# A change to a kernel

A Trainium2 kernel in Tile for eight cores. Each change is traced through the code before it is run; then its result is given, and at the end why.

## The inputs

From the reference program:

~~~python
D_MODEL = 1024
BATCH = 1
SEQ = 1024
DEPTH = 2
GRID_W = 64
CTX_LEN = 256
N_MIXERS = 3
N_HEADS = 16
N_KV_HEADS = 4
HEAD_DIM = D_MODEL // N_HEADS
Q_PER_KV = N_HEADS // N_KV_HEADS
QKV_DIM = (N_HEADS + 2 * N_KV_HEADS) * HEAD_DIM
ATTN_SCALE = HEAD_DIM ** -0.5
ROPE_THETA = 10000.0
BLOCK_Q = 128
WINDOW = 128
NA_WIN_H = 8
NA_WIN_W = 16
N_GROUPS = 4
EXPERTS_PER_GROUP = 8
N_EXPERTS = N_GROUPS * EXPERTS_PER_GROUP
TOP_K_IN_GROUP = 2
EXPERT_HIDDEN = D_MODEL // 2
MOE_BLOCK = 128
NORM_EPS = 1e-6
NEG_INF = -1e30
N_A_LAYERS = (DEPTH + N_MIXERS - 1) // N_MIXERS
N_B_LAYERS = (DEPTH + N_MIXERS - 2) // N_MIXERS
N_C_LAYERS = DEPTH // N_MIXERS
kernel_name = 'hybrid_dit_window_dense_natten_hmoe'
_drawn_inputs = setup_float32
def setup_float32(seed: int = 0) -> dict:
    key = jax.random.key(0)
    ks = jax.random.split(key, 24)
    def nrm(k, shape, s):
        return jax.random.normal(k, shape, jnp.float32) * s
    d, f, hd = D_MODEL, EXPERT_HIDDEN, N_HEADS * HEAD_DIM
    return {
        'x': nrm(ks[0], (BATCH, SEQ, d), 1.0),
        'c': nrm(ks[1], (BATCH, d), 1.0),
        'ctx': nrm(ks[2], (BATCH, CTX_LEN, d), 1.0),
        'c_ctx': nrm(ks[3], (d,), 1.0),
        'w_ada': nrm(ks[4], (DEPTH, d, 6 * d), 0.5 * d ** -0.5),
        'b_ada': nrm(ks[5], (DEPTH, 6 * d), 0.02),
        'g_attn': 1.0 + nrm(ks[6], (DEPTH, d), 0.05),
        'w_qkv': nrm(ks[7], (DEPTH, d, QKV_DIM), d ** -0.5),
        'w_o': nrm(ks[8], (DEPTH, hd, d), hd ** -0.5),
        'sink_a': nrm(ks[9], (N_A_LAYERS, N_HEADS), 1.0),
        'gq_b': 1.0 + nrm(ks[10], (N_B_LAYERS, HEAD_DIM), 0.05),
        'gk_b': 1.0 + nrm(ks[11], (N_B_LAYERS, HEAD_DIM), 0.05),
        'rpb_c': nrm(ks[12], (N_C_LAYERS, N_HEADS, 2 * NA_WIN_H - 1, 2 * NA_WIN_W - 1), 0.5),
        'g_ffn': 1.0 + nrm(ks[13], (DEPTH, d), 0.05),
        'w_group': nrm(ks[14], (DEPTH, d, N_GROUPS), d ** -0.5),
        'b_group': nrm(ks[15], (DEPTH, N_GROUPS), 0.01),
        'w_router': nrm(ks[16], (DEPTH, d, N_EXPERTS), d ** -0.5),
        'b_router': nrm(ks[17], (DEPTH, N_EXPERTS), 0.01),
        'w_gate': nrm(ks[18], (DEPTH, N_EXPERTS, d, f), d ** -0.5),
        'w_up': nrm(ks[19], (DEPTH, N_EXPERTS, d, f), d ** -0.5),
        'w_down': nrm(ks[20], (DEPTH, N_EXPERTS, f, d), f ** -0.5),
        'g_final': 1.0 + nrm(ks[21], (d,), 0.05),
    }
def setup_float32(seed=0):
    import zlib
    import numpy as np
    out = dict(_drawn_inputs(seed))
    spreads = {}
    factors = {'g_attn': 6.578,
     'sink_a': 8.0,
     'gq_b': 8.0,
     'gk_b': 8.0,
     'b_group': 8.0,
     'b_router': 6.091}
    for name, (base, spread) in spreads.items():
        noise = np.random.default_rng([zlib.crc32(name.encode()), seed]).standard_normal(out[name].shape)
        drawn = base * np.exp(spread * noise) if base else spread * noise
        out[name] = __import__('jax').numpy.asarray(drawn.astype(out[name].dtype))
    for name, factor in factors.items():
        out[name] = (out[name] * factor).astype(out[name].dtype)
    return out
def setup_inputs():
    return {k: jnp.asarray(v).astype(jnp.bfloat16) for k, v in setup_float32(0).items()}
~~~

## The kernel

This version passes the check below. Parts that the changes do not touch are left out, as marked.

~~~python
import numpy as np
import concourse.bass as bass
import concourse.tile as tile
from concourse import mybir
from concourse.mybir import ActivationFunctionType as AF, AluOpType as ALU, AxisListType as AX
dt = mybir.dt
BF, F16, F32, I32, U32 = dt.bfloat16, dt.float16, dt.float32, dt.int32, dt.uint32
RG = [list(range(8))]
CORES = ("core_a", "core_b", "hbm")
EPS = 1e-6
def input_shard_spec():
    return {
# ... lines 13 to 34 left out
        for half in range(2):
# ... lines 36 to 52 left out
def kernel(tc, ins, outs):
# ... lines 54 to 60 left out
    V, S, G, T = nc.vector, nc.scalar, nc.gpsimd, nc.tensor
    def bc(ap, n):
        return ap.unsqueeze(len(ap.shape)).broadcast_to([*ap.shape, n])
    def bcm(ap, n):
        return ap.unsqueeze(1).broadcast_to([ap.shape[0], n, *ap.shape[1:]])
# ... lines 66 to 69 left out
    P = es.enter_context(tc.sbuf_pool(name="P", bufs=1))
    PS = es.enter_context(tc.psum_pool(name="PS", bufs=1))
    DR = es.enter_context(tc.tile_pool(name="DR", bufs=1, space=bass.MemoryType.DRAM))
    def psA(name="psA", dtype=F32):
        return PS.tile([128, 512 if dtype == F32 else 1024], dtype, name=name, tag="A", bufs=3)
    def psB(name="psB", dtype=F32):
        return PS.tile([128, 512 if dtype == F32 else 1024], dtype, name=name, tag="B", bufs=3)
    def psC(name="psC", dtype=F32):
        return PS.tile([128, 512 if dtype == F32 else 1024], dtype, name=name, tag="C", bufs=2)
# ... lines 79 to 81 left out
    ident16 = P.tile([128, 128], F16, name="ident16")
    V.tensor_copy(ident16[:], identf[:])
    identb = P.tile([128, 128], BF, name="identb")
# ... lines 85 to 89 left out
    ones16 = P.tile([128, 128], F16, name="ones16")
# ... lines 91 to 100 left out
    iota_f = P.tile([128, 128], F32, name="iota_f")
    G.iota(iota_f[:], pattern=[[1, 128]], base=0, channel_multiplier=0, allow_small_or_imprecise_dtypes=True)
    iota16 = P.tile([128, 128], F16, name="iota16")
    V.tensor_copy(iota16[:], iota_f[:])
    pcol = P.tile([128, 1], F32, name="pcol")
# ... lines 106 to 110 left out
    rowsA = P.tile([44, 128], BF, name="rowsA")
    rowsB = P.tile([26, 128], BF, name="rowsB")
    dma = nc.sync.dma_start
    WE = P.tile([128, 5, 12288], BF, name="WE")
    wada = WE[:, 4].rearrange("p (l k f) -> p l k f", l=2, k=8)
# ... lines 116 to 119 left out
    xT = P.tile([128, 8, 160], F32, name="xT")
    modT = P.tile([128, 2, 48, 2], F32, name="modT")
    vecs = P.tile([128, 72], F32, name="vecs")
    GA = P.tile([128, 2, 2, 8, 2], F32, name="GA")
    gfin = vecs[:, 60:68]
    cosin = P.tile([128, 2, 128], F32, name="cosin")
    masks = P.tile([128, 4, 128], BF, name="masks")
    sinkb = P.tile([128, 16], BF, name="sinkb")
# ... lines 128 to 134 stand in the diff
    vdc = [DR.tile([256, 256], F16, name=f"vdc{l}") for l in range(2)]
    NTs = [1280, 1024]
    hfds = [DR.tile([NTs[l] + 128, 1024], BF, name=f"hfd{l}") for l in range(2)]
    d2s = [DR.tile([NTs[l] + 128, 1024], BF, name=f"d2_{l}") for l in range(2)]
# ... lines 139 to 145 left out
    def load_wo(l):
        w = ins["w_o"][l].rearrange("(k p) f -> p k f", p=128)
        for a in (0, 4):
            dma(out=wo_v[:, a:a + 4], in_=w[:, a:a + 4])
    def load_expert(l, e):
        dma(out=WE[:, e, 0:4096].rearrange("p (k f) -> p k f", k=8), in_=ins["w_gate"][l, e].rearrange("(k p) f -> p k f", p=128))
        dma(out=WE[:, e, 4096:8192].rearrange("p (k f) -> p k f", k=8), in_=ins["w_up"][l, e].rearrange("(k p) f -> p k f", p=128))
        dma(out=WE[:, e, 8192:12288].rearrange("p (k f) -> p k f", k=4), in_=ins["w_down"][l, e].rearrange("(k p) f -> p k f", p=128))
    def zero_fill(l):
# ... lines 155 to 160 stand in the diff
        dma(out=rowsA[0:8, :], in_=ins["c"][0].rearrange("(a b) -> a b", b=128))
# ... lines 162 to 172 stand in the diff
        dma(out=rowsB[16:24, :], in_=ins["g_final"][:].rearrange("(a b) -> a b", b=128))
        for hh in range(2):
            dma(out=rowsB[24:25, hh * 64:hh * 64 + 64], in_=ins["gq_b"][:, :])
            dma(out=rowsB[25:26, hh * 64:hh * 64 + 64], in_=ins["gk_b"][:, :])
        load_wqkv(0, 1)
        dma(out=masks[:], in_=mk_d[bass.ds(pid, 1)].rearrange("a p c t -> (a p) c t"))
        dma(out=wada[:, 1], in_=wad[1])
        for s in (0, 9):
            dma(out=kdl[s], in_=zt[:, 0:512].bitcast(F16))
            dma(out=vdl[s], in_=zt[:, 0:256].bitcast(F16))
# ... lines 183 to 219 stand in the diff
        V.tensor_copy(xT[:, :, 0:128], pt[:].rearrange("p (k t) -> p k t", t=128))
        pt2 = psC("pt_c", BF)
# ... lines 222 to 233 stand in the diff
        S.activation(ms[:, 0:n], ss[:, 0:n], AF.Ln, bias=epsc[:, 0:1], scale=1.0 / 1024)
        rs = W.tile([128, 160], F32, name="rs", tag="rs")
        S.activation(rs[:, 0:n], ms[:, 0:n], AF.Exp, scale=-0.5)
        return rs
    def norm_mod(W, l, j, n, out32, out16, dtype=BF):
# ... lines 239 to 241 left out
        dst = out16 if out32 is None else out32
        for hf in range(2):
            ks = slice(4 * hf, 4 * hf + 4)
# ... lines 245 to 254 left out
    def attention(l, after_kv):
        W = es2.enter_context(tc.sbuf_pool(name=f"AT{l}", bufs=1, reuse_waits="tile"))
        nT = 160
        e1 = ExitStack()
        W1 = e1.enter_context(tc.sbuf_pool(name=f"A1{l}", bufs=1, reuse_waits="tile"))
        wqkv = wq[l]
        hh16 = W1.tile([128, 8, 160], F16, name="hh16")
        if l == 0:
# ... lines 263 to 265 left out
            for hf in range(2):
                ks = slice(4 * hf, 4 * hf + 4)
# ... lines 268 to 317 left out
        if l == 0:
# ... lines 319 to 332 left out
            with tc.collective(replica_groups=RG, shared_outs=[kdl[:], kdc[:], vdl[:], vdc[0][:]], sems=1) as cc:
                (r,) = cc.sems
                inc = cc.remote_dma_broadcast_einops(kdl[1:9], kls[:].rearrange("p g t -> p (g t)"), remote_sem=r, repeat="R p f -> S R p f")
                inc += cc.remote_dma_broadcast_einops(kdc[:], kcs[:].rearrange("p g t -> p (g t)"), remote_sem=r, repeat="R p f -> S R p f")
                inc += cc.remote_dma_broadcast_einops(vdl[1:9], vsend[:, 0, :], remote_sem=r, repeat="R p f -> S R p f")
                inc += cc.remote_dma_broadcast_einops(vdc[0][:].rearrange("(r p) f -> r p f", p=32), vsend[0:32, 1, :], remote_sem=r, repeat="R p f -> S R p f")
                cc.wait_inc(r, inc, acquire=[kdl[:], kdc[:], vdl[:], vdc[0][:]])
            nkb = 5
            vt = W.tile([128, nkb, 4, 65], F16, name="vt")
# ... lines 342 to 345 left out
            K1c = W.tile([128, 4, 256], F16, name="K1c")
            K2c = W.tile([128, 4, 256], F16, name="K2c")
# ... lines 348 to 356 left out
        else:
# ... lines 358 to 366 left out
            nkb = 10
            vt = W.tile([128, nkb, 4, 65], F16, name="vt")
            G.memset(vt[:, :, :, 64:65], 1.0)
            proj_v()
            with tc.collective(replica_groups=RG, shared_outs=[kdst, vt[:, 0:8, :, 0:64], vdc[1][:]], sems=1) as cc:
                (r,) = cc.sems
                inc = cc.remote_dma_broadcast_einops(kdst.rearrange("p r g t -> p r (g t)"), ksend[:].rearrange("p g t -> p (g t)"), remote_sem=r, repeat="R p f -> S p R f")
                inc += cc.remote_dma_broadcast_einops(vdc[1][:].rearrange("(r p) f -> r p f", p=32), vsend[0:32, 1, :], remote_sem=r, repeat="R p f -> S R p f")
                inc += cc.remote_dma_broadcast_einops(vt[:, 0:8, :, 0:64], vsend[:, 0, :].rearrange("p (g d) -> p g d", d=64), remote_sem=r, repeat="R p g d -> S p R g d")
                cc.wait_inc(r, inc, acquire=[kdst, vt[:, 0:8, :, 0:64], vdc[1][:]])
        for j in range(2):
            dma(out=vt[:, nkb - 2 + j, :, 0:64], in_=vdc[l][j * 128:(j + 1) * 128, :].rearrange("p (g d) -> p g d", d=64))
        for grp in groups[1:]:
# ... lines 380 to 385 stand in the diff
            QP1 = W.tile([128, 16, 128], F16, name="QP1")
            QC1 = W.tile([128, 16, 32], F16, name="QC1")
            QC2 = W.tile([128, 16, 32], F16, name="QC2")
            Q2 = W.tile([128, 16, 128], F16, name="Q2")
            QP2 = W.tile([128, 16, 128], F16, name="QP2")
# ... lines 391 to 401 left out
        else:
            Q1 = W.tile([128, 16, 128], F16, name="Q1_1")
            QP1 = W.tile([128, 16, 128], F16, name="QP1_1")
# ... lines 405 to 410 left out
            kc1 = W.tile([128, 4, 256], F16, name="kc1")
            V.tensor_copy(kc1[:].rearrange("p g (r t) -> p g r t", t=32), kall[:, :, :, 128:160].rearrange("p r g t -> p g r t"))
        e1.close()
        W = es2.enter_context(tc.sbuf_pool(name=f"A2{l}", bufs=1, reuse_waits="tile"))
# ... lines 415 to 473 stand in the diff
                    ks = slice((kb - 3) * 128, (kb - 2) * 128)
                    k1 = K1[:, kb, g, :] if lat else K1c[:, g, ks]
                    k2 = K2[:, kb, g, :] if lat else K2c[:, g, ks]
                    T.matmul(st[:], k1, (Q1 if lat else QP1)[:, gs, :], start=True, stop=False)
# ... lines 478 to 485 left out
            op = psC("op")
            o3 = op[:, 0:260].rearrange("p (h d) -> p h d", d=65)
            for hh in range(4):
                for kb in range(nkb):
# ... lines 490 to 536 stand in the diff
            y3 = yp[:, 0:480].rearrange("p (c t) -> p c t", t=160)
            for m in ms_:
                for k in range(8):
                    T.matmul(y3[:, m - m0, 0:nq], wo_v[:, k, m * 128:(m + 1) * 128], oT[:, k, 0:nq], start=k == 0, stop=k == 7)
            for m in ms_:
# ... lines 542 to 548 stand in the diff
        NT = 8 * nT
        C = 10 if l == 0 else 8
        segs = [(0, 128), (128, 160)][:TT]
        hfd, d2 = hfds[l], d2s[l]
# ... lines 553 to 558 stand in the diff
            for k in range(8):
                T.transpose(tp[0:b - a, k * 128:(k + 1) * 128], hb[:, k, a:b], identb[:])
            V.tensor_copy(htok[0:b - a, t, 0:512], tp[0:b - a, 0:512])
            S.activation(htok[0:b - a, t, 512:1024], tp[0:b - a, 512:1024], AF.Copy)
        with tc.collective(replica_groups=RG, shared_outs=[hfd[0:NT]], sems=1) as cc:
            (r,) = cc.sems
            inc = cc.remote_dma_broadcast_einops(hfd[0:1024].rearrange("(r p) f -> r p f", p=128), htok[:, 0, :], remote_sem=r, repeat="R p f -> S R p f")
            if TT == 2:
                inc += cc.remote_dma_broadcast_einops(hfd[1024:1280].rearrange("(r p) f -> r p f", p=32), htok[0:32, 1, :], remote_sem=r, repeat="R p f -> S R p f")
            cc.wait_inc(r, inc, acquire=[hfd[0:NT]])
        L = W.tile([128, TT, 36], F32, name="L")
        V.memset(L[:], 0.0)
        lp = psC("lp")
# ... lines 572 to 578 stand in the diff
            return W.tile(shape, dtype, name=name)
        m4 = wt([128, TT], "m4")
        V.tensor_reduce(m4[:], L[:, :, 0:4], AX.X, ALU.max)
# ... lines 582 to 611 left out
        gs = W.tile([128, C, 4], F32, name="gs")
        gc = W.tile([32, 8, 4], F32, name="gc")
        with tc.collective(replica_groups=RG, shared_outs=[gs[:, 0:8]] + [gc[:]] * (TT - 1), sems=1) as cc:
            (r,) = cc.sems
            inc = cc.remote_dma_broadcast_einops(gs[:, 0:8], gw[:, 0, :], remote_sem=r, rearrange="R p (S e) -> S p R e", sizes={"e": 4})
            if TT == 2:
                inc += cc.remote_dma_broadcast_einops(gc[:], gw[0:32, 1, :], remote_sem=r, rearrange="R p (S e) -> S p R e", sizes={"e": 4})
            cc.wait_inc(r, inc, acquire=[gs[:, 0:8]] + [gc[:]] * (TT - 1))
# ... lines 620 to 627 left out
        for c in range(C - 1):
            T.matmul(p3[:, c + 1:C, :], ones16[0:128, 0:128], bcm(M16[:, c, :], C - 1 - c), start=False, stop=c == C - 2)
        cp = psC("cp")
        for c in range(C):
# ... lines 632 to 654 stand in the diff
        pos = wt([128, C, 4], "pos")
        V.tensor_copy(pos[:], p3)
        far = wt([128, C, 4], "far")
        V.tensor_scalar(far[:], M16[:], -5000.0, 5000.0, op0=ALU.mult, op1=ALU.add)
        pst = wt([128, C, 4], "pst")
        V.tensor_tensor(pst[:], pos[:], far[:], op=ALU.add)
# ... lines 661 to 667 stand in the diff
        V.tensor_scalar(lowm[:], pst[:], 128.0, 10000.0, op0=ALU.is_lt, op1=ALU.mult)
        V.tensor_tensor(pov[:], pov[:], lowm[:], op=ALU.add)
# ... lines 670 to 679 stand in the diff
            oh = U.tile([128, C, 128], F16, name="oh", tag="oh", bufs=2)
            V.tensor_tensor(oh[:], bc(ps16[:, :, e], 128), bcm(iota16[:], C), op=ALU.is_equal)
            return slots(oh, lambda c: tw[:, c, e, :], U, nm)
        def lookup_float(bsc, U, nm):
            u = lambda shape, name, d=F32: U.tile(shape, d, name=name, tag=name)
            sel = u([128, 4], "sel")
            lt = u([128, 5], "lt")
            V.memset(lt[:, 4:5], 0.0)
            V.memset(lt[:, 0:1], 1.0)
            V.tensor_scalar(lt[:, 1:4], ob[:, 1:4], bsc, None, op0=ALU.is_le)
            V.tensor_tensor(sel[:], lt[:, 0:4], lt[:, 1:5], op=ALU.subtract)
            pr = u([128, C, 4], "pr")
            pf = u([128, C], "pf")
            V.tensor_tensor(pr[:], pov[:], bcm(sel[:], C), op=ALU.mult)
# ... lines 694 to 776 stand in the diff
            ffn(lookup_float(bcur[:], WBk, "x"), er, WBk)
            V.tensor_scalar(bcur[:], bcur[:], 1.0, None, op0=ALU.add)
        eb.close()
        W = es2.enter_context(tc.sbuf_pool(name=f"MC{l}", bufs=1, reuse_waits="tile"))
        rc = W.tile([128, TT, 8, 1024], BF, name="rc")
        rcs = [rc[0:b - a, t] for t, (a, b) in enumerate(segs)]
        with tc.collective(replica_groups=RG, shared_outs=rcs, sems=1) as cc:
            (r,) = cc.sems
            inc = 0
            for t, (a, b) in enumerate(segs):
                src = d2[8 * a:8 * b].rearrange("(s p) f -> s p f", p=b - a)
                inc += cc.remote_dma_broadcast_einops(rcs[t], src, remote_sem=r, rearrange="R S p f -> S p R f")
            cc.wait_inc(r, inc, acquire=rcs)
        for m0 in (0, 3, 6):
            ms_ = range(m0, min(m0 + 3, 8))
            yp = psB("yc")
            y3 = yp[:, 0:480].rearrange("p (c t) -> p c t", t=160)
            for m in ms_:
                for t, (a, b) in enumerate(segs):
                    for s in range(8):
                        T.matmul(y3[:, m - m0, a:b], rc[0:b - a, t, s, m * 128:(m + 1) * 128], identb[0:b - a, 0:b - a], start=s == 0, stop=s == 7)
            for m in ms_:
# ... lines 799 to 816 stand in the diff
                load_expert(l, e)
            zero_fill(l)
        attention(l, after_kv)
# ... lines 820 to 826 left out
    with tc.sbuf_pool(name="FIN", bufs=1, reuse_waits="tile") as W:
# ... lines 828 to 830 left out
        hb = W.tile([128, 8, 128], BF, name="hbfin")
        V.tensor_tensor(hb[:], h[:], bc(gfin, 128), op=ALU.mult)
        tp = psC("tp_f", BF)
# ... lines 834 to 838 left out
        with tc.collective(replica_groups=RG, shared_outs=[fa[:]], sems=1) as cc:
            (r,) = cc.sems
            inc = cc.remote_dma_broadcast_einops(fa[:], fo[:], remote_sem=r, repeat="R p f -> S p R f")
            cc.wait_inc(r, inc, acquire=[fa[:]])
        dma(out=out[0].rearrange("(r p) f -> p r f", p=128), in_=fa[:])
    es.close()
~~~

## The check

Each version is built for the chip and then run in the instruction-level simulator with its race detector on. The run must end, and the outputs must be finite and agree with the reference within bounds. A version can fail by a data race, a semaphore race, a deadlock, NaN or inf, wrong values, a read of memory that it has not written, or a refusal by the build. The simulator fills memory that was never written with NaN and refuses most reads of bytes that still belong to an earlier tile. Tile gives a tile its slot at its first write; tiles of one tag take their slots in the order in which the code first writes them, while other ready work may be reordered; a deadlock over slots is found when the kernel is built.

## Change 1, to the kernel above

~~~diff
--- before.py
+++ after.py
@@ -128,7 +128,6 @@
     sinkc = P.tile([128, 4], BF, name="sinkc")
     rbias = P.tile([128, 2, 36], BF, name="rbias")
     wr = P.tile([128, 2, 8, 36], BF, name="wr")
-    wrf = P.tile([128, 2, 8, 36], F32, name="wrf")
     kdl = DR.tile([10, 128, 512], F16, name="kdl")
     kdc = DR.tile([8, 128, 128], F16, name="kdc")
     vdl = DR.tile([10, 128, 256], F16, name="vdl")
@@ -155,6 +154,34 @@
         NT = NTs[l]
         dma(out=hfds[l][NT:NT + 128, :], in_=zt[:])
         dma(out=d2s[l][:].rearrange("(a p) f -> p a f", p=128), in_=bcm(zt[:], (NT + 128) // 128))
+    def lnexp_after(inst):
+        with tc.issue_after(inst.ins):
+            S.preload_act_table_set("natural_log_exp_and_others")
+    silh = P.tile([128, 8, 4], F16, name="silh")
+    def mod_part(l):
+        mps = psA("mps")
+        mp4 = mps[:, 0:24].rearrange("p (m f) -> p m f", f=4)
+        for m in range(6):
+            for k in range(8):
+                T.matmul(mp4[:, m, :], wada[:, l, k, m * 128:(m + 1) * 128], silh[:, k, :], start=k == 0, stop=k == 7)
+        msum = P.tile([128, 6, 4], F32, name=f"msum{l}")
+        V.tensor_copy(msum[:], mp4)
+        msend = P.tile([128, 6, 2], F32, name=f"msend{l}")
+        V.tensor_tensor(msend[:], msum[:, :, 0:2], msum[:, :, 2:4], op=ALU.add)
+        V.tensor_tensor(msend[:], msend[:], bc(vecs[:, 16 + 6 * l:22 + 6 * l], 2), op=ALU.add)
+        with tc.collective(replica_groups=RG, shared_outs=[modT[:, l]], sems=1) as cc:
+            (r,) = cc.sems
+            inc = cc.remote_dma_broadcast_einops(modT[:, l].rearrange("p (r m) t -> p r (m t)", r=8), msend[:].rearrange("p a b -> p (a b)"), remote_sem=r, repeat="R p f -> S p R f")
+            cc.wait_inc(r, inc, acquire=[modT[:, l]])
+        V.scalar_tensor_tensor(GA[:, l, 0], modT[:, l, 8:16, :], 1.0, bc(vecs[:, 28 + 8 * l:36 + 8 * l], 2), op0=ALU.add, op1=ALU.mult)
+    def mod_rest():
+        mod_part(1)
+        load_wo(0)
+        pt = psC("pt_rowsB", BF)
+        T.transpose(pt[:, 0:26], rowsB[:], identb[0:26, 0:26])
+        V.tensor_copy(vecs[:, 44:70], pt[:, 0:26])
+        for l in range(2):
+            V.scalar_tensor_tensor(GA[:, l, 1], modT[:, l, 32:40, :], 1.0, bc(vecs[:, 44 + 8 * l:52 + 8 * l], 2), op0=ALU.add, op1=ALU.mult)
     with tc.sbuf_pool(name="ADA", bufs=1) as pa:
         xtok = pa.tile([128, 1024], BF, name="xtok")
         ctok = pa.tile([32, 1024], BF, name="ctok")
@@ -162,11 +189,11 @@
         dma(out=rowsA[8:16, :], in_=ins["c_ctx"][:].rearrange("(a b) -> a b", b=128))
         dma(out=rowsA[16:28, :], in_=ins["b_ada"][:].rearrange("l (a b) -> (l a) b", b=128))
         dma(out=rowsA[28:44, :], in_=ins["g_attn"][:].rearrange("l (a b) -> (l a) b", b=128))
+        dma(out=xtok[:], in_=ins["x"][0])
+        dma(out=ctok[:], in_=ins["ctx"][0])
         wad = [ins["w_ada"][l].rearrange("(k p) f -> p k f", p=128) for l in range(2)]
         for a in (0, 4):
             dma(out=wada[:, 0, a:a + 4], in_=wad[0][:, a:a + 4])
-        dma(out=xtok[:], in_=ins["x"][0])
-        dma(out=ctok[:], in_=ins["ctx"][0])
         load_wqkv(0, 0)
         dma(out=cosin[:], in_=cs_d[bass.ds(pid, 1)].rearrange("a p c t -> (a p) c t"))
         dma(out=rowsB[0:16, :], in_=ins["g_ffn"][:].rearrange("l (a b) -> (l a) b", b=128))
@@ -183,37 +210,6 @@
         dma(out=sinkb[:], in_=rowb(ins["sink_a"][0:1, :], 128))
         for hh in range(4):
             dma(out=sinkc[hh * 32:hh * 32 + 32, :], in_=rowb(ins["sink_a"][0:1, :].rearrange("a (g h) -> a g h", h=4)[:, :, hh], 32))
-        pt = psC("pt_rows", BF)
-        T.transpose(pt[:, 0:44], rowsA[:], identb[0:44, 0:44])
-        V.tensor_copy(vecs[:, 0:44], pt[:, 0:44])
-        sil = pa.tile([128, 16], F32, name="sil")
-        S.activation(sil[:], vecs[:, 0:16], AF.Silu)
-        silh = pa.tile([128, 8, 4], F16, name="silh")
-        s3 = sil[:].rearrange("p (t k) -> p k t", t=2)
-        V.tensor_copy(silh[:, :, 0:2], s3)
-        V.tensor_tensor(silh[:, :, 2:4], s3, silh[:, :, 0:2], op=ALU.subtract)
-        for l in range(2):
-            mps = psA("mps")
-            mp4 = mps[:, 0:24].rearrange("p (m f) -> p m f", f=4)
-            for m in range(6):
-                for k in range(8):
-                    T.matmul(mp4[:, m, :], wada[:, l, k, m * 128:(m + 1) * 128], silh[:, k, :], start=k == 0, stop=k == 7)
-            msum = pa.tile([128, 6, 4], F32, name=f"msum{l}")
-            V.tensor_copy(msum[:], mp4)
-            msend = pa.tile([128, 6, 2], F32, name=f"msend{l}")
-            V.tensor_tensor(msend[:], msum[:, :, 0:2], msum[:, :, 2:4], op=ALU.add)
-            V.tensor_tensor(msend[:], msend[:], bc(vecs[:, 16 + 6 * l:22 + 6 * l], 2), op=ALU.add)
-            with tc.collective(replica_groups=RG, shared_outs=[modT[:, l]], sems=1) as cc:
-                (r,) = cc.sems
-                inc = cc.remote_dma_broadcast_einops(modT[:, l].rearrange("p (r m) t -> p r (m t)", r=8), msend[:].rearrange("p a b -> p (a b)"), remote_sem=r, repeat="R p f -> S p R f")
-                cc.wait_inc(r, inc, acquire=[modT[:, l]])
-            V.scalar_tensor_tensor(GA[:, l, 0], modT[:, l, 8:16, :], 1.0, bc(vecs[:, 28 + 8 * l:36 + 8 * l], 2), op0=ALU.add, op1=ALU.mult)
-        load_wo(0)
-        pt = psC("pt_rowsB", BF)
-        T.transpose(pt[:, 0:26], rowsB[:], identb[0:26, 0:26])
-        V.tensor_copy(vecs[:, 44:70], pt[:, 0:26])
-        for l in range(2):
-            V.scalar_tensor_tensor(GA[:, l, 1], modT[:, l, 32:40, :], 1.0, bc(vecs[:, 44 + 8 * l:52 + 8 * l], 2), op0=ALU.add, op1=ALU.mult)
         pt = psC("pt_x", BF)
         for k in range(8):
             T.transpose(pt[:, k * 128:(k + 1) * 128], xtok[:, k * 128:(k + 1) * 128], identb[:])
@@ -222,12 +218,23 @@
         for k in range(8):
             T.transpose(pt2[:, k * 32:(k + 1) * 32], ctok[:, k * 128:(k + 1) * 128], identb[0:32, 0:32])
         V.tensor_copy(xT[:, :, 128:160], pt2[:, 0:256].rearrange("p (k t) -> p k t", t=32))
+        pt = psC("pt_rows", BF)
+        T.transpose(pt[:, 0:44], rowsA[:], identb[0:44, 0:44])
+        V.tensor_copy(vecs[:, 0:44], pt[:, 0:44])
+        sil = pa.tile([128, 16], F32, name="sil")
+        lnexp_after(S.activation(sil[:], vecs[:, 0:16], AF.Silu))
+        s3 = sil[:].rearrange("p (t k) -> p k t", t=2)
+        V.tensor_copy(silh[:, :, 0:2], s3)
+        V.tensor_tensor(silh[:, :, 2:4], s3, silh[:, :, 0:2], op=ALU.subtract)
+        mod_part(0)
     def rstd_of(W, n, dtype=BF):
         sq = W.tile([128, 8, 160], dtype, name="sq", tag="sq")
         on = onesf if dtype is F32 else onesb
         ss = psC("ss")
         for a, b in ((0, 3), (3, 6), (6, 8)):
-            S.activation(sq[:, a:b, 0:n], xT[:, a:b, 0:n], AF.Square)
+            si = S.activation(sq[:, a:b, 0:n], xT[:, a:b, 0:n], AF.Square)
+            if a == 0:
+                lnexp_after(si)
             for k in range(a, b):
                 T.matmul(ss[:, 0:n], on[:], sq[:, k, 0:n], start=k == 0, stop=k == 7)
         ms = W.tile([128, 160], F32, name="ms", tag="ms")
@@ -380,6 +387,9 @@
             proj(grp)
             rope(grp[0], len(grp))
         after_kv()
+        if l == 0:
+            V.tensor_scalar(gqk[:, 0:1], vecs[:, 68:69], 0.125, None, op0=ALU.mult)
+            V.tensor_copy(gqk[:, 1:2], vecs[:, 69:70])
         nq = 160 if l == 0 else 128
         if l == 0:
             Q1 = W.tile([128, 16, 128], F16, name="Q1")
@@ -415,59 +425,57 @@
         osb = W.tile([128, 16, 64], F16, name="osb")
         oT = W.tile([128, 8, 160], F16, name="oT")
         nm_all = W.tile([128, 16], F16, name="nm_all")
-        def push_rows(nm, ncol, dsts):
-            D = W.tile([128, 4, 128], F16, name="D", tag="D", bufs=2)
-            V.tensor_tensor(D[:, 0:ncol, :], bcm(ident16[:], ncol), bc(nm, 128), op=ALU.mult)
+        mxs = W.tile([128, 16, 3], F32, name="mxs")
+        if l == 0:
+            esk = W.tile([128, 16], F32, name="esk")
+            V.tensor_copy(mxs[:, :, 2], sinkb[:])
+        def push_rows(cols, n, dsts):
             rp = psA("rp")
-            T.matmul(rp[:, 0:ncol * 128], ones16[:], D[:, 0:ncol, :].rearrange("p a b -> p (a b)"), start=True, stop=True)
+            for i, c in enumerate(cols):
+                T.matmul(rp[:, i * 128:(i + 1) * 128], c.broadcast_to([128, 128]), ident16[:], start=True, stop=True)
             for dst, eng in dsts:
+                src_ = rp[64:65, 0:n].rearrange("p (a b) -> p a b", b=dst.shape[2])
                 if eng is S:
-                    S.activation(dst, rp[64:65, 0:ncol * 128].rearrange("p (a b) -> p a b", b=dst.shape[2]), AF.Copy)
+                    S.activation(dst, src_, AF.Copy)
                 else:
-                    V.tensor_copy(dst, rp[64:65, 0:ncol * 128].rearrange("p (a b) -> p a b", b=dst.shape[2]))
-        for g in range(4):
-            mx = W.tile([128, 4, 4], F32, name="mx", tag="mx", bufs=2)
-            if l == 0:
-                for hh in range(4):
-                    hd = 4 * g + hh
+                    V.tensor_copy(dst, src_)
+        def scores_max(g):
+            gs = slice(4 * g, 4 * g + 4)
+            for hh in range(4):
+                hd = 4 * g + hh
+                if l == 0:
                     sp = psA("sp_lat")
                     T.matmul(sp[:, 0:384], Q1[:, hd, :], K1[:, :, g, :], start=True, stop=False)
                     T.matmul(sp[:, 0:128], identb[:], masks[:, 0, :], start=False, stop=False)
                     T.matmul(sp[:, 256:384], identb[:], masks[:, 1, :], start=False, stop=True)
-                    V.tensor_reduce(mx[:, 0, hh:hh + 1], sp[:, 0:384], AX.X, ALU.max)
-                for h2 in range(2):
-                    sp = psA("sp_ctx")
-                    for hh in range(2):
-                        T.matmul(sp[:, hh * 256:hh * 256 + 256], QP1[:, 4 * g + 2 * h2 + hh, 0:128], K1c[:, g, :], start=True, stop=True)
-                    V.tensor_reduce(mx[:, 1, 2 * h2:2 * h2 + 2], sp[:].rearrange("p (h k) -> p h k", k=256), AX.X, ALU.max)
-                V.tensor_tensor(mx[:, 0], mx[:, 0], mx[:, 1], op=ALU.max)
-                V.tensor_tensor(mx[:, 0], mx[:, 0], sinkb[:, 4 * g:4 * g + 4], op=ALU.max)
-            else:
-                for hh in range(4):
-                    hd = 4 * g + hh
+                    V.tensor_reduce(mxs[:, hd, 0:1], sp[:, 0:384], AX.X, ALU.max)
+                else:
                     for b in range(2):
                         sp = psA("sp")
                         T.matmul(sp[:], Q1[:, hd, :], kall[:, 4 * b:4 * b + 4, g, 0:128], start=True, stop=True)
-                        V.tensor_reduce(mx[:, b, hh:hh + 1], sp[:], AX.X, ALU.max)
-                for h2 in range(2):
-                    sp = psA("sp")
-                    for hh in range(2):
-                        T.matmul(sp[:, hh * 256:hh * 256 + 256], QP1[:, 4 * g + 2 * h2 + hh, :], kc1[:, g, :], start=True, stop=True)
-                    V.tensor_reduce(mx[:, 2, 2 * h2:2 * h2 + 2], sp[:].rearrange("p (h k) -> p h k", k=256), AX.X, ALU.max)
-                V.tensor_tensor(mx[:, 0], mx[:, 0], mx[:, 1], op=ALU.max)
-                V.tensor_tensor(mx[:, 0], mx[:, 0], mx[:, 2], op=ALU.max)
-            nm = nm_all[:, 4 * g:4 * g + 4]
-            V.tensor_scalar(nm, mx[:, 0], -1.0, None, op0=ALU.mult)
+                        V.tensor_reduce(mxs[:, hd, b:b + 1], sp[:], AX.X, ALU.max)
+            kc_ = K1c if l == 0 else kc1
+            for h2 in range(2):
+                sp = psA("sp_ctx")
+                hd = 4 * g + 2 * h2
+                for hh in range(2):
+                    T.matmul(sp[:, hh * 256:hh * 256 + 256], QP1[:, hd + hh, 0:128], kc_[:, g, :], start=True, stop=True)
+                V.tensor_reduce(mxs[:, hd:hd + 2, 1 + l], sp[:].rearrange("p (h k) -> p h k", k=256), AX.X, ALU.max)
+            nm = nm_all[:, gs]
+            V.tensor_reduce(nm, mxs[:, gs, :], AX.X, ALU.max)
+            V.tensor_scalar(nm, nm, -1.0, None, op0=ALU.mult)
+            cols = [nm_all[:, 4 * g + i:4 * g + i + 1] for i in range(4)]
+            if l == 0:
+                push_rows(cols, 512, [(Q2[64:65, gs, :], S), (QP2[64:65, gs, 0:128], S)])
+                V.tensor_tensor(esk[:, gs], sinkb[:, gs], nm, op=ALU.add)
+                S.activation(esk[:, gs], esk[:, gs], AF.Exp)
+            else:
+                push_rows(cols, 512, [(Q1[64:65, gs, :], S), (QP1[64:65, gs, :], V)])
+        def attend(g):
             gs = slice(4 * g, 4 * g + 4)
-            if l == 0:
-                push_rows(nm, 4, [(Q2[64:65, gs, :], S), (QP2[64:65, gs, 0:128], V)])
-                esk = W.tile([128, 4], F32, name="esk", tag="esk", bufs=2)
-                V.tensor_tensor(esk[:], sinkb[:, gs], nm, op=ALU.add)
-                S.activation(esk[:], esk[:], AF.Exp)
-            else:
-                push_rows(nm, 4, [(Q1[64:65, gs, :], S), (QP1[64:65, gs, :], V)])
             pT = W.tile([128, nkb, 512], F16, name="pT", tag="pT", bufs=2)
-            for kb in range(nkb):
+            order = range(nkb) if l == 1 else (1, 0, 2, 3, 4)
+            for kb in order:
                 st = psB("st")
                 if l == 0:
                     lat = kb < 3
@@ -490,47 +498,70 @@
                     T.matmul(o3[:, hh, :], pT[:, kb, hh * 128:hh * 128 + 128], vt[:, kb, g, :], start=kb == 0, stop=kb == nkb - 1)
             den = W.tile([128, 4], F32, name="den", tag="den", bufs=2)
             if l == 0:
-                V.tensor_tensor(den[:], o3[:, :, 64], esk[:], op=ALU.add)
+                V.tensor_tensor(den[:], o3[:, :, 64], esk[:, gs], op=ALU.add)
                 V.reciprocal(den[:], den[:])
             else:
                 V.reciprocal(den[:], o3[:, :, 64])
             V.tensor_tensor(osb[:, gs, :], o3[:, :, 0:64], bc(den[:], 64), op=ALU.mult)
-            if l == 0:
+            tp = psC("tp_o", F16)
+            for c in range(2):
+                hd = 4 * g + 2 * c
+                T.transpose(tp[:, c * 128:(c + 1) * 128], osb[:, hd:hd + 2, :].rearrange("p h d -> p (h d)"), ident16[:])
+            S.activation(oT[:, 2 * g:2 * g + 2, 0:128], tp[:, 0:256].rearrange("p (c t) -> p c t", t=128), AF.Copy)
+        def ctx_max():
+            mc = W.tile([128, 4], F32, name="mc")
+            for gp in range(2):
                 sp = psA("sp_cc")
-                T.matmul(sp[:, 0:256], QC1[:, gs, :], K1c[:, g, :], start=True, stop=True)
-                mc = W.tile([128, 1], F32, name="mc", tag="mc", bufs=2)
-                V.tensor_reduce(mc[:], sp[:, 0:256], AX.X, ALU.max)
-                V.tensor_tensor(mc[:], mc[:], sinkc[:, g:g + 1], op=ALU.max)
-                nmc = W.tile([128, 1], F16, name="nmc", tag="nmc", bufs=2)
-                V.tensor_scalar(nmc[:], mc[:], -1.0, None, op0=ALU.mult)
-                push_rows(nmc[:], 1, [(QC2[64:65, gs, :], V)])
-                ec = W.tile([128, 1], F32, name="ec", tag="ec", bufs=2)
-                V.tensor_tensor(ec[:], sinkc[:, g:g + 1], nmc[:], op=ALU.add)
-                S.activation(ec[:], ec[:], AF.Exp)
+                for j in range(2):
+                    g = 2 * gp + j
+                    T.matmul(sp[:, j * 256:j * 256 + 256], QC1[:, 4 * g:4 * g + 4, :], K1c[:, g, :], start=True, stop=True)
+                V.tensor_reduce(mc[:, 2 * gp:2 * gp + 2], sp[:].rearrange("p (h k) -> p h k", k=256), AX.X, ALU.max)
+            V.tensor_tensor(mc[:], mc[:], sinkc[:], op=ALU.max)
+            nmc = W.tile([128, 4], F16, name="nmc")
+            V.tensor_scalar(nmc[:], mc[:], -1.0, None, op0=ALU.mult)
+            push_rows([nmc[:, g:g + 1] for g in range(4)], 512, [(QC2[64:65, :, :], S)])
+            ec = W.tile([128, 4], F32, name="ec")
+            V.tensor_tensor(ec[:], sinkc[:], nmc[:], op=ALU.add)
+            S.activation(ec[:], ec[:], AF.Exp)
+            return ec
+        def ctx_attend(ec):
+            pc = W.tile([128, 2, 512], F16, name="pc")
+            for gp in range(2):
                 st = psB("st_c")
+                for j2 in range(2):
+                    g = 2 * gp + j2
+                    for j in range(2):
+                        ks = slice(j * 128, 128 + j * 128)
+                        o = st[:, (2 * j2 + j) * 128:(2 * j2 + j) * 128 + 128]
+                        T.matmul(o, K1c[:, g, ks], QC1[:, 4 * g:4 * g + 4, :], start=True, stop=False)
+                        T.matmul(o, K2c[:, g, ks], QC2[:, 4 * g:4 * g + 4, :], start=False, stop=True)
+                S.activation(pc[:, gp, :], st[:], AF.Exp)
+            op = psC("op_c")
+            o3 = op[:, 0:260].rearrange("p (h d) -> p h d", d=65)
+            for g in range(4):
                 for j in range(2):
-                    ks = slice(j * 128, 128 + j * 128)
-                    T.matmul(st[:, j * 128:j * 128 + 128], K1c[:, g, ks], QC1[:, gs, :], start=True, stop=False)
-                    T.matmul(st[:, j * 128:j * 128 + 128], K2c[:, g, ks], QC2[:, gs, :], start=False, stop=True)
-                pc = W.tile([128, 256], F16, name="pc", tag="pc", bufs=2)
-                S.activation(pc[:], st[:, 0:256], AF.Exp)
-                op = psC("op_c")
-                for j in range(2):
-                    T.matmul(op[:, 0:65], pc[:, j * 128:j * 128 + 128], vt[:, 3 + j, g, :], start=j == 0, stop=j == 1)
-                dc = W.tile([128, 1], F32, name="dc", tag="dc", bufs=2)
-                V.tensor_tensor(dc[:], op[:, 64:65], ec[:], op=ALU.add)
-                V.reciprocal(dc[:], dc[:])
-                oc = W.tile([128, 64], F16, name="oc", tag="oc", bufs=2)
-                V.tensor_scalar(oc[:], op[:, 0:64], dc[:], None, op0=ALU.mult)
-                tp = psC("tp_c", F16)
-                T.transpose(tp[0:64, 0:128], oc[:], ident16[:])
-                t4 = tp[0:64, 0:128].rearrange("p (c h t) -> p c h t", h=2, t=32)
-                for half in range(2):
-                    V.tensor_copy(oT[half * 64:half * 64 + 64, 2 * g:2 * g + 2, 128:160], t4[:, :, half, :])
-        tp = psC("tp_o", F16)
-        for c in range(8):
-            T.transpose(tp[:, c * 128:(c + 1) * 128], osb[:, 2 * c:2 * c + 2, :].rearrange("p h d -> p (h d)"), ident16[:])
-        V.tensor_copy(oT[:, :, 0:128], tp[:].rearrange("p (c t) -> p c t", t=128))
+                    a = (2 * (g % 2) + j) * 128
+                    T.matmul(o3[:, g, :], pc[:, g // 2, a:a + 128], vt[:, 3 + j, g, :], start=j == 0, stop=j == 1)
+            dc = W.tile([128, 4], F32, name="dc")
+            V.tensor_tensor(dc[:], o3[:, :, 64], ec[:], op=ALU.add)
+            V.reciprocal(dc[:], dc[:])
+            oc = W.tile([128, 4, 64], F16, name="oc")
+            V.tensor_tensor(oc[:], o3[:, :, 0:64], bc(dc[:], 64), op=ALU.mult)
+            tp = psC("tp_c", F16)
+            for g in range(4):
+                T.transpose(tp[0:64, g * 128:(g + 1) * 128], oc[:, g, :], ident16[:])
+            t4 = tp[0:64, 0:512].rearrange("p (c h t) -> p c h t", h=2, t=32)
+            for half in range(2):
+                V.tensor_copy(oT[half * 64:half * 64 + 64, :, 128:160], t4[:, :, half, :])
+        scores_max(0)
+        if l == 0:
+            ec = ctx_max()
+        for g in range(4):
+            if g < 3:
+                scores_max(g + 1)
+            attend(g)
+            if g == 0 and l == 0:
+                ctx_attend(ec)
         for m0 in (0, 3, 6):
             ms_ = range(m0, min(m0 + 3, 8))
             yp = psB("yp")
@@ -542,7 +573,9 @@
                 for a, b, w in [(0, 128, 0)] + ([(128, 160, 1)] if l == 0 else []):
                     V.scalar_tensor_tensor(xT[:, m, a:b], y3[:, m - m0, a:b], modT[:, l, 16 + m, w:w + 1], xT[:, m, a:b], op0=ALU.mult, op1=ALU.add)
     def moe(l):
-        NFL = 2
+        NFL, FS = 2, 64
+        NU = 18
+        NB = 80
         W = es2.enter_context(tc.sbuf_pool(name=f"MO{l}", bufs=1, reuse_waits="tile"))
         TT = 2 if l == 0 else 1
         nT = 160 if l == 0 else 128
@@ -553,6 +586,10 @@
         h = W.tile([128, 8, 160], F32, name="h32")
         hb = W.tile([128, 8, 160], BF, name="hb")
         norm_mod(W, l, 1, nT, h, hb)
+        hl = W.tile([128, 8, 160], BF, name="hl")
+        for hf in range(2):
+            ks = slice(4 * hf, 4 * hf + 4)
+            (V if hf else G).tensor_tensor(hl[:, ks, 0:nT], h[:, ks, 0:nT], hb[:, ks, 0:nT], op=ALU.subtract)
         htok = W.tile([128, TT, 1024], BF, name="htok")
         for t, (a, b) in enumerate(segs):
             tp = psC("tp_h", BF)
@@ -572,7 +609,9 @@
         l3 = lp[:, 0:72].rearrange("p (t f) -> p t f", f=36)
         for t, (a, b) in enumerate(segs):
             for k in range(8):
-                T.matmul(l3[0:b - a, t, :], h[:, k, a:b], wrf[:, l, k, :], start=k == 0, stop=k == 7)
+                T.matmul(l3[0:b - a, t, :], hb[:, k, a:b], wr[:, l, k, :], start=k == 0, stop=False)
+            for k in range(8):
+                T.matmul(l3[0:b - a, t, :], hl[:, k, a:b], wr[:, l, k, :], start=False, stop=k == 7)
             V.tensor_tensor(L[0:b - a, t, :], l3[0:b - a, t, :], rbias[0:b - a, l, :], op=ALU.add)
         TP = 128
         def wt(shape, name, dtype=F32):
@@ -632,23 +671,23 @@
             T.matmul(cp[:, 0:4], ones16[0:128, :], M16[:, c, :], start=c == 0, stop=c == C - 1)
         cnt = wt([128, 4], "cnt")
         V.tensor_copy(cnt[:], cp[:, 0:4])
-        thr = wt([128, 10], "thr")
-        V.tensor_scalar(thr[:], iota_f[:, 1:11], 128.0, None, op0=ALU.mult)
-        ovc = wt([128, 4, 10], "ovc")
-        V.tensor_tensor(ovc[:], bc(cnt[:], 10), bcm(thr[:], 4), op=ALU.is_gt)
+        thr = wt([128, NU], "thr")
+        V.tensor_scalar(thr[:], iota_f[:, 0:NU], float(FS), 128.0, op0=ALU.mult, op1=ALU.add)
+        ovc = wt([128, 4, NU], "ovc")
+        V.tensor_tensor(ovc[:], bc(cnt[:], NU), bcm(thr[:], 4), op=ALU.is_gt)
         ov = wt([128, 4], "ov")
         V.tensor_reduce(ov[:], ovc[:], AX.X, ALU.add)
         ob = wt([128, 5], "ob")
         V.memset(ob[:, 0:1], 0.0)
         for e in range(4):
             V.tensor_tensor(ob[:, e + 1:e + 2], ob[:, e:e + 1], ov[:, e:e + 1], op=ALU.add)
-        tabs = wt([128, 3, 32], "tabs")
-        tab = wt([128, 32], "tab")
+        tabs = wt([128, 3, NB], "tabs")
+        tab = wt([128, NB], "tab")
         for e in range(3):
-            V.tensor_scalar(tabs[:, e], iota_f[:, 0:32], ob[:, e + 1:e + 2], None, op0=ALU.is_ge)
+            V.tensor_scalar(tabs[:, e], iota_f[:, 0:NB], ob[:, e + 1:e + 2], None, op0=ALU.is_ge)
         V.tensor_tensor(tab[:], tabs[:, 0], tabs[:, 1], op=ALU.add)
         V.tensor_tensor(tab[:], tab[:], tabs[:, 2], op=ALU.add)
-        tabi = wt([128, 32], "tabi", I32)
+        tabi = wt([128, NB], "tabi", I32)
         V.tensor_copy(tabi[:], tab[:])
         novi = wt([128, 1], "novi", I32)
         V.tensor_scalar(novi[:], ob[:, 4:5], float(NFL), 0.0, op0=ALU.subtract, op1=ALU.max)
@@ -661,7 +700,7 @@
         ps16 = wt([128, C, 4], "ps16", F16)
         V.tensor_scalar(ps16[:], pst[:], 2000.0, None, op0=ALU.min)
         ob128 = wt([128, 4], "ob128")
-        V.tensor_scalar(ob128[:], ob[:, 0:4], 128.0, -128.0, op0=ALU.mult, op1=ALU.add)
+        V.tensor_scalar(ob128[:], ob[:, 0:4], float(FS), -128.0, op0=ALU.mult, op1=ALU.add)
         pov = wt([128, C, 4], "pov")
         V.tensor_tensor(pov[:], pst[:], bcm(ob128[0:128], C), op=ALU.add)
         lowm = wt([128, C, 4], "lowm")
@@ -670,10 +709,9 @@
         tw = wt([128, C, 4, 4], "tw", F16)
         idf = wt([128, C], "idf")
         G.iota(idf[:], pattern=[[128, C]], base=-NT, channel_multiplier=1, allow_small_or_imprecise_dtypes=True)
-        G.tensor_copy(tw[:, :, :, 0], bc(idf[:], 4))
+        V.tensor_tensor(tw[:, :, :, 0], bc(idf[:], 4), pos[:], op=ALU.subtract)
         V.tensor_copy(tw[:, :, :, 1], gs[:])
         V.tensor_tensor(tw[:, :, :, 2], gs[:], tw[:, :, :, 1], op=ALU.subtract)
-        G.memset(tw[:, :, :, 3], 1.0)
         bcur = wt([128, 1], "bcur")
         G.memset(bcur[:], 0.0)
         def lookup_static(e, U, nm):
@@ -694,83 +732,81 @@
             V.tensor_reduce(pf[:], pr[:], AX.X, ALU.add)
             b128 = u([128, 1], "b128")
             if isinstance(bsc, float):
-                V.memset(b128[:], bsc * 128.0)
+                V.memset(b128[:], bsc * FS)
             else:
-                V.tensor_scalar(b128[:], bsc, 128.0, None, op0=ALU.mult)
+                V.tensor_scalar(b128[:], bsc, float(FS), None, op0=ALU.mult)
             p16 = u([128, C], "p16", F16)
             V.tensor_scalar(p16[:], pf[:], b128[:], 2000.0, op0=ALU.subtract, op1=ALU.min)
             wf = u([128, C], "wf")
             V.tensor_tensor(pr[:], gs[:], bcm(sel[:], C), op=ALU.mult)
             V.tensor_reduce(wf[:], pr[:], AX.X, ALU.add)
             tf = u([128, C, 4], "tf", F16)
-            V.tensor_copy(tf[:], tw[:, :, 0, :])
+            V.tensor_tensor(tf[:, :, 0], idf[:], p16[:], op=ALU.subtract)
             V.tensor_copy(tf[:, :, 1], wf[:])
             V.tensor_tensor(tf[:, :, 2], wf[:], tf[:, :, 1], op=ALU.subtract)
-            oh = U.tile([128, C, 128], F16, name="oh", tag="oh", bufs=2)
-            V.tensor_tensor(oh[:], bc(p16[:], 128), bcm(iota16[:], C), op=ALU.is_equal)
-            return slots(oh, lambda c: tf[:, c, :], U, nm)
-        def slots(oh, twc, U, nm):
-            ip = psC("ip")
+            oh = U.tile([128, C, FS], F16, name="ohf", tag="ohf")
+            V.tensor_tensor(oh[:], bc(p16[:], FS), bcm(iota16[:, 0:FS], C), op=ALU.is_equal)
+            return slots(oh, lambda c: tf[:, c, :], U, nm, FS)
+        slot_id = wt([128, 1], "slot_id")
+        V.tensor_scalar(slot_id[:], pcol[:], float(NT), None, op0=ALU.add)
+        def slots(oh, twc, U, nm, n=128):
+            ip = psB("ip")
             for c in range(C):
-                T.matmul(ip[:, 0:4], oh[:, c, :], twc(c), start=c == 0, stop=c == C - 1)
-            iw = U.tile([128, 4], F32, name="iw", tag="iw" + nm)
-            V.tensor_copy(iw[:], ip[:, 0:4])
-            ix = U.tile([128, 3], F32, name="ix", tag="ix" + nm)
-            V.tensor_scalar(ix[:, 0:1], iw[:, 3:4], -1.0, 1.0, op0=ALU.mult, op1=ALU.add)
-            V.scalar_tensor_tensor(ix[:, 1:2], ix[:, 0:1], pcol[:], iw[:, 0:1], op0=ALU.mult, op1=ALU.add)
+                T.matmul(ip[0:n, 0:4], oh[:, c, 0:n], twc(c), start=c == 0, stop=c == C - 1)
             iu = U.tile([128, 1], U32, name="iu", tag="iu" + nm)
-            V.tensor_scalar(iu[:], ix[:, 1:2], float(NT), None, op0=ALU.add)
-            V.tensor_tensor(ix[:, 2:3], iw[:, 1:2], iw[:, 2:3], op=ALU.add)
+            V.tensor_scalar(iu[0:n], ip[0:n, 0:1], slot_id[0:n], None, op0=ALU.add)
+            ix = U.tile([128, 1], F32, name="ix", tag="ix" + nm)
+            V.tensor_reduce(ix[0:n], ip[0:n, 1:3], AX.X, ALU.add)
             xg = U.tile([128, 1024], BF, name="xg", tag="xg" + nm)
-            G.indirect_dma_start(out=xg[:], out_offset=None, in_=hfd[:], in_offset=bass.IndirectOffsetOnAxis(ap=iu[:, 0:1], axis=0))
-            return iu, ix, xg
+            G.indirect_dma_start(out=xg[0:n], out_offset=None, in_=hfd[:], in_offset=bass.IndirectOffsetOnAxis(ap=iu[0:n, 0:1], axis=0))
+            return iu, ix, xg, n
         def ffn(st, ereg, U):
-            iu, ix, xg = st
+            iu, ix, xg, n = st
             tp = psC("tp_x", BF)
             for k in range(8):
-                T.transpose(tp[:, k * 128:(k + 1) * 128], xg[:, k * 128:(k + 1) * 128], identb[:])
-            xe = U.tile([128, 8, 128], BF, name="xe", tag="xe", bufs=2)
-            xf = xe[:].rearrange("p k s -> p (k s)")
-            V.tensor_copy(xf[:, 0:512], tp[:, 0:512])
-            S.activation(xf[:, 512:1024], tp[:, 512:1024], AF.Copy)
+                T.transpose(tp[:, k * n:(k + 1) * n], xg[0:n, k * 128:(k + 1) * 128], identb[0:n, 0:n])
+            xe = U.tile([128, 1024], BF, name="xe", tag="xe", bufs=2)
+            V.tensor_copy(xe[:, 0:4 * n], tp[:, 0:4 * n])
+            S.activation(xe[:, 4 * n:8 * n], tp[:, 4 * n:8 * n], AF.Copy)
             if isinstance(ereg, int):
                 wv = WE[:, ereg]
             else:
                 wv = WE[:, 0:4][:, bass.ds(ereg, 1)].rearrange("p a f -> p (a f)")
             gp = psA("gp")
             up = psB("up")
-            for m in range(4):
-                for k in range(8):
-                    T.matmul(gp[:, m * 128:(m + 1) * 128], wv[:, k * 512 + m * 128:k * 512 + m * 128 + 128], xe[:, k, :], start=k == 0, stop=k == 7)
-            for m in range(4):
-                for k in range(8):
-                    T.matmul(up[:, m * 128:(m + 1) * 128], wv[:, 4096 + k * 512 + m * 128:4096 + k * 512 + m * 128 + 128], xe[:, k, :], start=k == 0, stop=k == 7)
+            for ps, base in ((gp, 0), (up, 4096)):
+                for m in range(4):
+                    for k in range(8):
+                        o = base + k * 512 + m * 128
+                        T.matmul(ps[:, m * n:(m + 1) * n], wv[:, o:o + 128], xe[:, k * n:(k + 1) * n], start=k == 0, stop=k == 7)
             sg = U.tile([128, 512], F32, name="sg", tag="sg", bufs=2)
-            S.activation(sg[:], gp[:], AF.Silu)
-            hid = U.tile([128, 4, 128], BF, name="hid", tag="hid", bufs=2)
-            V.tensor_tensor(hid[:].rearrange("p m s -> p (m s)"), up[:], sg[:], op=ALU.mult)
+            S.activation(sg[:, 0:4 * n], gp[:, 0:4 * n], AF.Silu)
+            hid = U.tile([128, 512], BF, name="hid", tag="hid", bufs=2)
+            V.tensor_tensor(hid[:, 0:4 * n], up[:, 0:4 * n], sg[:, 0:4 * n], op=ALU.mult)
             ys = U.tile([128, 1024], BF, name="ys", tag="ys", bufs=2)
-            for n in range(2):
-                yp = (psA if n == 0 else psB)("yd")
+            for half in range(2):
+                yp = (psA if half == 0 else psB)("yd")
                 for m in range(4):
-                    T.matmul(yp[:], hid[:, m, :], wv[:, 8192 + m * 1024 + n * 512:8192 + m * 1024 + n * 512 + 512], start=m == 0, stop=m == 3)
-                if n == 0:
-                    S.activation(ys[:, 0:512], yp[:], AF.Copy, scale=ix[:, 2:3])
+                    o = 8192 + m * 1024 + half * 512
+                    T.matmul(yp[0:n, :], hid[:, m * n:(m + 1) * n], wv[:, o:o + 512], start=m == 0, stop=m == 3)
+                if half == 0:
+                    S.activation(ys[0:n, 0:512], yp[0:n, :], AF.Copy, scale=ix[0:n])
                 else:
-                    V.tensor_scalar(ys[:, 512:1024], yp[:], ix[:, 2:3], None, op0=ALU.mult)
-            G.indirect_dma_start(out=d2[:], out_offset=bass.IndirectOffsetOnAxis(ap=iu[:, 0:1], axis=0), in_=ys[:], in_offset=None, compute_op=ALU.add)
+                    V.tensor_scalar(ys[0:n, 512:1024], yp[0:n, :], ix[0:n], None, op0=ALU.mult)
+            G.indirect_dma_start(out=d2[:], out_offset=bass.IndirectOffsetOnAxis(ap=iu[0:n, 0:1], axis=0), in_=ys[0:n], in_offset=None, compute_op=ALU.add)
         eb = ExitStack()
         WBk = eb.enter_context(tc.sbuf_pool(name=f"MB{l}", bufs=1, reuse_waits="tile"))
         sts = [lookup_static(e, WBk, f"s{e}") for e in range(4)]
+        ffn(sts[0], 0, WBk)
         fl = []
         for b in range(NFL):
             er = T.value_load(tabi[0:1, b:b + 1], min_val=0, max_val=3)
             fl.append((lookup_float(float(b), WBk, f"f{b}"), er))
-        for e in range(4):
+        for e in range(1, 4):
             ffn(sts[e], e, WBk)
         for st, er in fl:
             ffn(st, er, WBk)
-        nov = nc.values_load(novi[0:1, 0:1], min_val=0, max_val=20)
+        nov = nc.values_load(novi[0:1, 0:1], min_val=0, max_val=72)
         V.memset(bcur[:], float(NFL))
         with tc.For_i(0, nov, 1) as it:
             er = T.value_load(tabi[0:1, bass.ds(it + NFL, 1)], min_val=0, max_val=3)
@@ -799,18 +835,16 @@
                 for a, b, w in [(0, 128, 0)] + ([(128, 160, 1)] if l == 0 else []):
                     V.scalar_tensor_tensor(xT[:, m, a:b], y3[:, m - m0, a:b], modT[:, l, 40 + m, w:w + 1], xT[:, m, a:b], op0=ALU.mult, op1=ALU.add)
     gqk = P.tile([128, 2], F32, name="gqk")
-    V.tensor_scalar(gqk[:, 0:1], vecs[:, 68:69], 0.125, None, op0=ALU.mult)
-    V.tensor_copy(gqk[:, 1:2], vecs[:, 69:70])
     for l in range(2):
         es2 = ExitStack()
         def after_kv():
             if l == 0:
+                mod_rest()
                 for lw in range(2):
                     dma(out=rbias[:, lw, 0:4], in_=rowb(ins["b_group"][lw:lw + 1, :], 128))
                     dma(out=rbias[:, lw, 4:36], in_=rowb(ins["b_router"][lw:lw + 1, :], 128))
                     dma(out=wr[:, lw, :, 0:4], in_=ins["w_group"][lw].rearrange("(k p) f -> p k f", p=128))
                     dma(out=wr[:, lw, :, 4:36], in_=ins["w_router"][lw].rearrange("(k p) f -> p k f", p=128))
-                G.tensor_copy(wrf[:], wr[:])
             else:
                 load_wo(1)
             for e in range(4):
~~~

### Trace

1. Hunks in order.
 - 128: drops `wrf`.
 - 155: adds `lnexp_after`; `silh`, `msum{l}` and `msend{l}` move into P; adds `mod_part` and `mod_rest` (PSUM tags A and C).
 - 162: `xtok`/`ctok` loads come earlier.
 - 183 and 222: the modulation work is split; layer 0 stays in ADA, and table preloads are added.
 - 380: `gqk` is written after `after_kv()`.
 - 415 and 490: attention is restructured (`mxs`, `esk`, `push_rows`, batched context part).
 - 542, 553, 572: `hl`; router as `hb`/`hl` against bf16 `wr`.
 - 632 to 670: overflow blocks of FS = 64; `tw` loses its memset.
 - 694: `lookup_float`, `slots` and `ffn` take n; `ip` moves to tag B.
 - 799: `gqk` writes leave; `mod_rest()` joins `after_kv`.

2. Modulation. Does layer 1 find its inputs? `silh` is written in columns 0:2 and 2:4 before `mod_part(0)`, and lives in P, so the later `mod_part(1)` still has it. `wada` is `WE[:, 4]`, while the expert loads printed in `after_kv` fill `WE[:, e]` for e 0 to 3. `load_wo(0)` still follows `mod_part(1)` in code order, so a write over `wada` would be a WAR that Tile tracks. `GA[:, l, 1]` reads `vecs[:, 44:60]`, written just above it, and `modT` of both layers. No early reader shows in the printed lines.

3. `gqk` reads `vecs[:, 68:70]`; these are columns 24:26 of the rowsB transpose into `vecs[:, 44:70]`. The write sits after `after_kv()`, which runs `mod_rest()` in layer 0. The q/k norm gains belong to the second layer; the lines that use them are left out, so nothing more is claimed.

4. `push_rows`. The stationary operand is a [128,1] column broadcast to 128 columns, the moving one `ident16`. The output is out[m, n] = sum over k of c[k]·I[k, n] = c[n] on every row, hence on row 64. Do four `start=True` matmuls in one bank spoil each other? The Trainium skill says `first_mm` clears bits, not data, over the bank; nothing accumulates here and the columns are disjoint, so the data stand. For `QC2`, n = 512 splits into 16 heads of 32, and column g·128 + h·32 + t lands on head 4g+h.

5. `mxs` fill. Layer 0: column 0 from `sp_lat`, column 1+0 = 1 from context, column 2 from `sinkb`. Layer 1: columns 0 and 1 for b = 0, 1, column 2 from context. All three are written before the reduce over them. The reduce writes F16 by max; a max adds nothing up, and rounding was already in F16 for `nm`. The same rounded `nm` feeds `esk` and the pushed row, so the softmax shift cancels.

6. `attend` for g = 0: `scores_max(1)` precedes it, with pushed rows limited to each group's own heads. `order` (1, 0, 2, 3, 4) only changes the score order; all five `pT` blocks are written before the output matmuls, whose start and stop remain at kb 0 and nkb−1. `ctx_attend` uses `vt` blocks 3 and 4 and fills `oT` tokens 128:160 before the wo matmul.

7. Router: `hb` group k 0 to 7 opens with start at k = 0, then `hl` continues it and stops at k = 7; one accumulation, finite. `hl` halves go to Pool and Vector with SBUF operands only.

8. Overflow sizes: the largest count is 1280, and (1280 − 128)/64 = 18 = NU. Four experts give at most 72 blocks, below NB = 80; `it + NFL` reaches at most 71. `ob128` = 64·ob − 128 makes `pov` = pos − 128 + 64·ob. These agree.

9. Slot ids: column 0 of `tw` is `idf - pos`. At slot s the single match gives id − NT − s, and `slot_id` at partition s adds NT + s, which returns id. An empty slot gives NT + s, a spare row. Magnitudes stay below 2048, exact in F16.

10. Column 3 of `tw`. Who writes it? `tw = wt([128, C, 4, 4], "tw", F16)` still has four columns. The writes are `tw[:, :, :, 0]`, `tw[:, :, :, 1]` and `tw[:, :, :, 2]`; `G.memset(tw[:, :, :, 3], 1.0)` is removed, and no line from there to `slots` replaces it. Who reads it? `lookup_static` passes `lambda c: tw[:, c, e, :]`, four columns, and `slots` runs `T.matmul(ip[0:n, 0:4], oh[:, c, 0:n], twc(c), ...)`. At e = 0, c = 0 the moving operand is `tw[:, 0, 0, 0:4]`, whose last 2-byte element per partition has had no write. Trips c = 1 through 9 repeat this.

11. Does dropping its consumer help? `iu` and `ix` take `ip` columns 0 and 1:3, so column 3 of the product is unused and no gathered id or weight changes. The matmul still fetches the bytes: they are either fresh (NaN) or left by an earlier pool's tile at that address, and both reads are faults under the check.

12. `tf` has the same hole: `V.tensor_copy(tf[:], tw[:, :, 0, :])` formerly filled all four columns, and now only 0, 1 and 2 are written while `tf[:, c, :]` is read whole. It is met after the static lookups.

13. `ffn` with n = 64: transposes pack 8·64 = 512 columns of `tp`; `xe` copies 0:256 and 256:512; `gp` uses 256 columns; `ys[0:64]` is scattered with `iu[0:64]`. Rows 64 and up of `xg` are not read. Shapes agree.

14. Weighing: one fault is certain on every schedule, since no writer of `tw[:, :, :, 3]` exists. It is met at layer 0's `lookup_static(0)`, before `tf`. A NaN in `ip` column 3 would be only its consequence and reaches no output. The forecast is that the run stops on an unwritten read.

Verdict before the run: it reads memory that it has not written, or goes out of bounds (chance of passing: 6 in 100).

### Result

The version read memory that it had not written, or went out of bounds.

~~~text
concourse.bass_interp.WorkerFailure: Worker process crashed during simulation: 1 (exit code 1), 2 (exit code 1), 3 (exit code 1), 4 (exit code 1), 5 (exit code 1), 6 (exit code 1), 7 (exit code 1), 8 (exit code 1)
Worker 1 raised RuntimeError: Attempt to read data for sbuf tensor tw_1448 (id: 127) accessed memory that's potentially conflicting with
- Q2_681 (line 399, id: 66)
(The other workers' errors are in this exception's `raised`, and on stderr.)
~~~

## Trying a fix

Steps 10 and 12 found this. `tw_1448` in the message is `tw`; its unwritten column 3 still holds bytes of `Q2_681`, the earlier `Q2`. Since `slots` uses only products 0 to 2, both lookups and the `ip` output need three columns; restoring fills would feed an unused product.

~~~diff
--- before.py
+++ after.py
@@ -718,5 +718,5 @@
             oh = U.tile([128, C, 128], F16, name="oh", tag="oh", bufs=2)
             V.tensor_tensor(oh[:], bc(ps16[:, :, e], 128), bcm(iota16[:], C), op=ALU.is_equal)
-            return slots(oh, lambda c: tw[:, c, e, :], U, nm)
+            return slots(oh, lambda c: tw[:, c, e, 0:3], U, nm)
         def lookup_float(bsc, U, nm):
             u = lambda shape, name, d=F32: U.tile(shape, d, name=name, tag=name)
@@ -747,5 +747,5 @@
             oh = U.tile([128, C, FS], F16, name="ohf", tag="ohf")
             V.tensor_tensor(oh[:], bc(p16[:], FS), bcm(iota16[:, 0:FS], C), op=ALU.is_equal)
-            return slots(oh, lambda c: tf[:, c, :], U, nm, FS)
+            return slots(oh, lambda c: tf[:, c, 0:3], U, nm, FS)
         slot_id = wt([128, 1], "slot_id")
         V.tensor_scalar(slot_id[:], pcol[:], float(NT), None, op0=ALU.add)
@@ -753,5 +753,5 @@
             ip = psB("ip")
             for c in range(C):
-                T.matmul(ip[0:n, 0:4], oh[:, c, 0:n], twc(c), start=c == 0, stop=c == C - 1)
+                T.matmul(ip[0:n, 0:3], oh[:, c, 0:n], twc(c), start=c == 0, stop=c == C - 1)
             iu = U.tile([128, 1], U32, name="iu", tag="iu" + nm)
             V.tensor_scalar(iu[0:n], ip[0:n, 0:1], slot_id[0:n], None, op0=ALU.add)
~~~

Every column that the matmul now fetches has a writer in both lookups, and `iu` and `ix` read only `ip` columns 0 and 1:3, all still produced. Tile sizes, tags and buffers are unchanged, so space and slots stay as built. The remaining risk is a fault hidden behind the first: the 64-row blocks, the loop, layer 1's attention or router rounding. The printed arithmetic for these agrees, so passing is likely. Chance of passing: 87 in 100.

The patched version passed the check.

The run confirms that reading three columns in both lookups removes the refused read, and that nothing behind it fails; it does not test the `tw` and `tf` slices separately, and the patched version was not run on a chip. The patch cures the fault: the unwritten column is no longer fetched. It gives up no overlap and no part of the change. Filling column 3 of both tiles would be another place to mend.

## Why change 1 failed

The deciding rule is the check's: the simulator refuses most reads of bytes that still belong to an earlier tile, this matmul's moving operand among them, whether or not any line uses the product.

The kernel before the change was protected by `G.memset(tw[:, :, :, 3], 1.0)`, and for `tf` by `V.tensor_copy(tf[:], tw[:, :, 0, :])`, which filled four columns.

On a chip, by the code, stale bytes would reach only product column 3, which no line reads, so only the checker objects (not run).

The trace in hindsight. The forecast was right and by the true cause; steps 10 and 12 hold. Step 1 has two loose labels, neither bearing on the fault: the hunk at 542 sets `FS`, `NU` and `NB`, not `hl`, and `lookup_float` takes no n but passes `FS` to `slots`. Recounted: (1280 − 128)/64 = 18, four experts give 72 blocks, and `it + NFL` ends at 71. Step 11 left open fresh NaN or an earlier tile's bytes; the message settles it as the latter. Step 12's second fault, `tf`, is absent from the patched version, which reads `tf[:, c, 0:3]`; its own failure is not run. Step 3 on the q/k gains and step 6 on how `pT` is filled rested partly on left-out lines.

To carry over. When a change removes the write of one part of a tile because its consumer is gone, check every instruction that still reads the tile whole. Either narrow that read, and the output with it where the shapes are tied, or keep a write of the part.
